# A change to a kernel

A Trainium2 kernel in raw Bass. Each change is traced through the code before it is run; then its result is given, and at the end why.

## The inputs

From the reference program:

~~~python
D_MODEL = 1024
BATCH = 1
SEQ = 256
DEPTH = 4
N_MIXERS = 3
N_MLA_LAYERS = (DEPTH + 2) // 3
N_SWA_LAYERS = (DEPTH + 1) // 3
N_FOX_LAYERS = DEPTH // 3
BLOCK = 128
NEG_INF = -1e30
RMS_EPS = 1e-6
LN_EPS = 1e-5
DEEPNORM_ALPHA = (2 * DEPTH) ** 0.25
DEEPNORM_BETA = (8 * DEPTH) ** -0.25
MLA_HEADS = 16
MLA_NOPE_DIM = 64
MLA_ROPE_DIM = 32
MLA_V_DIM = 64
MLA_Q_RANK = 384
MLA_KV_RANK = 256
ROPE_THETA = 10000.0
MLA_WIDTH = MLA_HEADS * MLA_V_DIM
MLA_IN = MLA_Q_RANK + MLA_KV_RANK + MLA_ROPE_DIM + MLA_WIDTH
SWA_Q_HEADS = 16
SWA_KV_HEADS = 4
SWA_GROUP = SWA_Q_HEADS // SWA_KV_HEADS
SWA_HEAD_DIM = 64
WINDOW = 128
SWA_WIDTH = SWA_Q_HEADS * SWA_HEAD_DIM
SWA_KV_WIDTH = SWA_KV_HEADS * SWA_HEAD_DIM
SWA_IN = 2 * SWA_WIDTH + 2 * SWA_KV_WIDTH
FOX_HEADS = 16
FOX_HEAD_DIM = 64
FOX_WIDTH = FOX_HEADS * FOX_HEAD_DIM
FOX_IN = 4 * FOX_WIDTH + FOX_HEADS
DEPTH_2 = 1
POOL_WINDOWS = (2, 4, 8, 16)
POOL_GROUPS = len(POOL_WINDOWS)
POOL_WIDTH = D_MODEL // 2
EPS = 1e-6
def setup_inputs(seed=0):
    out = dict(first_inputs(seed))
    for name, value in second_inputs(seed + 1).items():
        if name != "x":
            out[name + "_2"] = value
    return out
def setup_inputs(seed=0):
    import zlib
    import numpy as np
    out = dict(_drawn_inputs(seed))
    spreads = {}
    factors = {'mla_q_norm': 8.0,
     'mla_kv_norm': 8.0,
     'swa_sinks': 8.0,
     'b_ada_2': 4.449,
     'norm_mix_g_2': 8.0,
     'pool_scale_2': 3.227,
     'norm_ffn_g_2': 23.878,
     'norm_final_g_2': 7.813}
    for name, (base, spread) in spreads.items():
        noise = np.random.default_rng([zlib.crc32(name.encode()), seed]).standard_normal(out[name].shape)
        drawn = base * np.exp(spread * noise) if base else spread * noise
        out[name] = jnp.asarray(drawn.astype(out[name].dtype))
    for name, factor in factors.items():
        out[name] = (out[name] * factor).astype(out[name].dtype)
    return out
~~~

## The kernel

This version passes the check below. Parts that the changes do not touch are left out, as marked.

~~~python
import concourse.bass as bass
import numpy as np
from concourse import mybir
from contextlib import ExitStack
F32 = mybir.dt.float32
F32R = mybir.dt.float32r
U32 = mybir.dt.uint32
ALU = mybir.AluOpType
ACT = mybir.ActivationFunctionType
AX = mybir.AxisListType
P = 128
S = 256
B = S // P
D = 1024
KD = D // P
DEPTH = 4
# ... lines 17 to 19 left out
NEG = -1e30
HEADS = 16
HD = 64
Q_RANK, KV_RANK, ROPE = 384, 256, 32
MLA_DK = HD + ROPE
MLA_IN = Q_RANK + KV_RANK + ROPE + D
LATENT = Q_RANK + KV_RANK
MLA_GATE = LATENT + ROPE
SWA_KV = 4
SWA_GROUP = HEADS // SWA_KV
# ... lines 30 to 38 left out
TOPK = 16
HK = PEER_HEADS * TOPK
COLS = 512
CK = 4
CHUNK = CK * COLS
PIECE = CHUNK // 2
PACE = 15
PK = CK // 2
RAW = 2
RING = 4
PAIRS = 2
ADA_UNITS = 6 * D // COLS // DEPTH
ARENA = NKEYS * S
X_TOK = 22528
REST = X_TOK + B * D
KEPT = [("ident", P), ("iota", NKEYS), ("zeros", P)]
TABLES = KEPT + [("causal", 384), ("dist", 384), ("ones", S),
                 ("mcos", 32), ("msin", 32), ("bcos", 16), ("bsin", 16), ("headrow", HEADS)]
KEPT_W = sum(n for _, n in KEPT)
TABLE_W = sum(n for _, n in TABLES)
# ... lines 59 to 65 left out
    own = np.where(j <= i, 0.0, NEG)
# ... lines 67 to 82 left out
    rows = np.zeros((P, 2, S), np.float32)
# ... lines 84 to 95 left out
class Unit:
    def __init__(self, plan, kind, dst, how, ktiles=KD, cols=COLS, pieces=0, k0=0, col0=0, tiles=4, width=P, pair=None):
        self.kind, self.dst, self.how = kind, dst, how
        self.ktiles, self.cols, self.pieces, self.k0, self.col0 = ktiles, cols, pieces, k0, col0
# ... lines 100 to 105 stand in the diff
        self.fulls = (plan[-1].fulls if plan else 0) + (pieces == 0)
        self.part_count = []
        for engine, _ in how:
            engines = ("act", "dve") if engine == "both" else (engine,)
            for e in engines:
                self.count[e] += 1
            self.part_count.append({e: self.count[e] for e in engines})
        plan.append(self)
# ... lines 114 to 117 left out
def build(nc, x_in, stream, table_in, bands_in, ln_in, mla_norm_in, sinks_in, wf_in, bf_in, c_in, bada_in, g2_in,
          pool_w_in, pool_scale_in, aug_in, keys_in, x_spill, mod_rows, out):
    n_chunks = stream.shape[0]
    with ExitStack() as ctx:
        def sb(name, shape, dt=F32):
            return ctx.enter_context(nc.sbuf_tensor(name, shape, dt))
        def sem(name):
            return ctx.enter_context(nc.semaphore(name))
        raw = sb("raw", [P, RAW, CHUNK])
# ... lines 127 to 130 left out
        arena = sb("arena", [P, ARENA])
# ... lines 132 to 141 left out
        sink_exp = sb("sink_exp", [P, 4, 2])
        sink = sb("sink", [P, HEADS])
        wf = sb("wf", [P, KD, HEADS])
# ... lines 145 to 152 stand in the diff
            names = [n for n, _ in TABLES]
            a = sum(n for _, n in TABLES[:names.index(name)])
            n = dict(TABLES)[name]
            if a < KEPT_W:
                return kept[:, a:a + n]
            return arena[:, REST + a - KEPT_W:REST + a - KEPT_W + n]
        def cut(at, *dims):
            n = int(np.prod(dims))
            v = arena[:, at:at + n]
            if len(dims) == 1:
                return v
            names = "abc"[:len(dims)]
            spec = {names[k]: dims[k] for k in range(1, len(dims))}
            return v.rearrange(f"p ({' '.join(names)}) -> p {' '.join(names)}", **spec)
        def bank_of(unit, part):
            return banks[:, 2 * unit.pair + part, :]
# ... lines 169 to 171 left out
        gain = cut(31232, D)
        mla = dict(h=cut(0, B, MLA_IN), q=cut(3392, B, HEADS * MLA_DK), kv=cut(6464, B, HEADS * 2 * HD),
                   k=cut(10560, B, HEADS * MLA_DK), qT=cut(13632, HEADS, S), kT=cut(17728, HEADS, S),
                   o=cut(10560, B, D), tmp=cut(27200, 4, HEADS, 16), g=cut(28224, LATENT))
        attn = dict(qT=cut(0, KD, S), kT=cut(2048, KD, S), v=cut(4096, B, D), gate=cut(6144, B, D),
# ... lines 177 to 183 stand in the diff
                    tmp=cut(27136, 4, MOBA_HEADS, 8), ps=cut(27392, PG),
                    bands=cut(29184, B, PG, S))
        peer = dict(h=cut(6144, B, D), qT=cut(8192, 2 * PEER_HEADS, S), keys=cut(12288, 2 * PEER_HEADS * NKEYS),
# ... lines 187 to 200 left out
        plan = []
        def turn_units(dstT, tiles, width=P, how=COPY2, t_at=0):
            found = []
            for t0 in range(0, tiles, 4):
                n = min(4, tiles - t0)
                cuts = [(t_at + t0, t_at + t0 + min(n, 2))] + ([(t_at + t0 + 2, t_at + t0 + n)] if n > 2 else [])
                dst = [cut if dstT is None else dstT[0:width, cut[0]:cut[1]] for cut in cuts]
                found.append(Unit(plan, "turn", dst, how[:len(dst)], col0=t0, tiles=n, width=width))
# ... lines 209 to 211 left out
        def token_units(dst, width, how=COPY2, pieces=4, **k):
            return [Unit(plan, "token", [dst[:, b, c:min(c + COLS, width)] for b in range(B)], how,
                         cols=min(COLS, width - c), pieces=pieces, **k) for c in range(0, width, COLS)]
        def feature_units(dst, tiles, how=COPY2):
            return [Unit(plan, "feature", [dst[:, t:t + 2], dst[:, t + 2:t + 4]], how, pieces=4) for t in range(0, tiles, 4)]
# ... lines 217 to 225 stand in the diff
            L = dict(kind=kind, l=l)
            L["xT"] = split_turn_units(KD)
            if kind == "mla":
                L["w_in"] = token_units(mla["h"], MLA_IN)
                L["cT"] = split_turn_units(5)
                L["q_up"] = token_units(mla["q"], HEADS * MLA_DK, ktiles=3, pieces=2)
# ... lines 232 to 244 stand in the diff
                L["f"] = [Unit(plan, "own", [forget[:, 0]], [("dve", "add_bias")])]
# ... lines 246 to 254 stand in the diff
        M["u"] = token_units(moba["u"], AW)
        M["q"] = token_units(moba["q"], AW)
# ... lines 257 to 276 left out
        kept_loaded = sem("kept_loaded")
        x_loaded, tables_loaded, ln_loaded, norm_loaded = sem("x_loaded"), sem("tables_loaded"), sem("ln_loaded"), sem("norm_loaded")
        spilled, keys_loaded, end_loaded = sem("spilled"), sem("keys_loaded"), sem("end_loaded")
        piece_hi, piece_lo, hidden_hi, hidden_lo = sem("piece_hi"), sem("piece_lo"), sem("hidden_hi"), sem("hidden_lo")
        fox_loaded, moba_loaded, g2_loaded, aug_loaded = sem("fox_loaded"), sem("moba_loaded"), sem("g2_loaded"), sem("aug_loaded")
        chunk_landed = [sem(f"chunk_landed{s}") for s in range(RAW)]
        piece_used, unit_full = sem("piece_used"), sem("unit_full")
        evac_act, evac_dve = sem("evac_act"), sem("evac_dve")
        x_ready, x_half, h_half = sem("x_ready"), sem("x_half"), sem("h_half")
        ln_used = sem("ln_used")
        dve_order, act_order = sem("dve_order"), sem("act_order")
        var_ready, dev_ready = sem("var_ready"), sem("dev_ready")
        squares_ready, latent_ready, gate_silu = sem("squares_ready"), sem("latent_ready"), sem("gate_silu")
        q_roped, k_roped, k_built = sem("q_roped"), sem("k_roped"), sem("k_built")
        scores_full, scores_taken, max_ready = sem("scores_full"), sem("scores_taken"), sem("max_ready")
        probs_ready, probsT_full, probsT_ready = sem("probs_ready"), sem("probsT_full"), sem("probsT_ready")
# ... lines 293 to 300 stand in the diff
        wf_split = sem("wf_split")
        key_matched = sem("key_matched")
        hot_ready, g_full, g_taken = sem("hot_ready"), sem("g_full"), sem("g_taken")
        rms_ready, stored = sem("rms_ready"), sem("stored")
        evac_sem = {"act": evac_act, "dve": evac_dve}
        def wait_full(eng, unit):
            if unit.pieces:
                eng.wait_ge(piece_used, unit.pieces_done)
            else:
                eng.wait_ge(unit_full, unit.fulls)
        def wait_put(eng, units):
            for e in ("act", "dve"):
                counts = [part[e] for u in units for part in u.part_count if e in part]
# ... lines 314 to 320 stand in the diff
        @block.sync
# ... lines 322 to 333 stand in the diff
                sp.dma_start(out[b * P:(b + 1) * P, :], y_end[:, b]).then_inc(stored, 16)
            sp.wait_ge(stored, 16 * B)
        @block.gpsimd
        def _(pool):
            def load(dst, src, signal):
                pool.dma_start(dst, src).then_inc(signal, 16)
            def rows(src):
                return src.partition_broadcast(P)
            load(c_col[:, :], c_in, c_loaded)
            load(mla["g"], rows(mla_norm_in[0]), norm_loaded)
            load(ln_gb.rearrange("p a n -> p (a n)"), rows(ln_in[0]), ln_loaded)
# ... lines 345 to 362 stand in the diff
                if l == 0:
# ... lines 364 to 376 stand in the diff
            load(peer["keys"], keys_in, keys_loaded)
            pool.wait_ge(x_ready, DEPTH + 1)
# ... lines 379 to 383 left out
            load(final_gain, rows(g2_in[2]), end_loaded)
        @block.tensor
# ... lines 386 to 393 stand in the diff
                return [w[:, s].rearrange("p (k n) -> p k n", n=COLS) for w in (w_hi, w_lo)]
            def drop_piece(mm):
                piece[0] += 1
                mm.then_inc(piece_used, 1)
            def parts_product(out, stationary, moving, first, last, **k):
                pe.matmul(out, stationary[0], moving[0], start=first, stop=False, **k)
                pe.matmul(out, stationary[0], moving[1], start=False, stop=False, **k)
                return pe.matmul(out, stationary[1], moving[0], start=False, stop=last, **k)
            def project(unit, late=()):
# ... lines 403 to 405 left out
                for _ in range(unit.pieces):
# ... lines 407 to 409 left out
                    for kt in range(min(PK, unit.ktiles - k)):
# ... lines 411 to 421 left out
                        else:
# ... lines 423 to 425 left out
                            for b in range(B):
                                mm = parts_product(two[1][:, b * 256:(b + 1) * 256],
# ... lines 428 to 431 left out
            def turn(unit, src):
                bank_free(unit)
                for t in range(unit.tiles):
                    for b in range(B):
                        c = (unit.col0 + t) * unit.width
                        mm = pe.transpose(bank_of(unit, t // 2)[0:unit.width, (t % 2) * S + b * P:(t % 2) * S + (b + 1) * P],
# ... lines 438 to 454 stand in the diff
                    if g >= 2:
                        pe.wait_ge(scores_taken, g - 1)
# ... lines 457 to 460 left out
                    for cols, qb, n in (((0, P), 0, P), ((P, 3 * P), 1, 2 * P)):
                        mm = pe.matmul(bank[:, cols[0]:cols[1]], qh[:, qb * P:(qb + 1) * P], kh[:, 0:n],
# ... lines 463 to 467 left out
                    mm.then_inc(scores_full, 1)
                def turn_probs(h):
# ... lines 470 to 475 left out
                    mm.then_inc(probsT_full, 1)
                def outputs(h):
                    g = g0 + h
                    pe.wait_ge(probsT_ready, g + 1)
                    if g >= 1:
                        pe.wait_ge(out_taken, g)
# ... lines 482 to 485 left out
                    pe.matmul(o[:, HD:2 * HD], pt[:, 2 * P:3 * P], v(h, 1), start=False, stop=True,
                              skip_group_check=True).then_inc(out_full, 1)
# ... lines 488 to 495 stand in the diff
                        outputs(i - 2)
                heads_done[0] += heads
            pe.wait_ge(x_loaded, 16)
            pe.wait_ge(kept_loaded, 16)
            for L in layers:
# ... lines 501 to 506 left out
                if L["kind"] == "mla":
# ... lines 508 to 518 left out
                    pe.wait_ge(k_built, l // 3 + 1)
                    for u in L["kT"]:
# ... lines 521 to 538 stand in the diff
                        project(u, L["xT"][1:] if i == 0 else ())
                    pe.wait_ge(wf_split, 1)
                    unit = L["f"][0]
                    bank_free(unit)
                    for k in range(KD):
                        mm = parts_product(bank_of(unit, 0)[0:HEADS, 0:S], [wf_hi[:, k], wf_lo[:, k]], [xT_hi[:, k], xT_lo[:, k]],
                                           k == 0, k == KD - 1)
# ... lines 546 to 562 stand in the diff
            wait_put(pe, M["hT"][0:1])
            for i, u in enumerate(M["u"] + M["q"] + M["k"] + M["v"] + M["gates"]):
# ... lines 565 to 567 left out
            pe.wait_ge(moba_loaded, 48)
            wait_put(pe, M["u"])
            for g in range(PG):
                for b in range(B):
                    mm = pe.matmul(bank_of(unit, g // 2)[:, (g % 2) * S:(g % 2 + 1) * S], moba["u"][:, b, g * P:(g + 1) * P],
                                   moba["bands"][:, b, g], start=(g % 2 == 0 and b == 0), stop=(b == B - 1), skip_group_check=True)
            mm.then_inc(unit_full, 1)
# ... lines 575 to 580 left out
            mm.then_inc(unit_full, 1)
# ... lines 582 to 591 left out
            pe.wait_ge(out_taken, heads_done[0])
# ... lines 593 to 600 left out
            pe.wait_ge(merged_ready, 1)
# ... lines 602 to 614 left out
            for j4, u in enumerate(E["scores"]):
# ... lines 616 to 621 left out
                mm.then_inc(unit_full, 1)
            assert piece[0] == FIRST_U and FIRST_U % RING == 0
            def first_table(j, s):
                pe.wait_ge(piece_lo, FIRST_U + j + s + 1)
# ... lines 626 to 629 left out
                mm.then_inc(piece_used, 1)
            def gates(m, s):
# ... lines 632 to 636 left out
                mm.then_inc(g_full, 1)
            def second_table(j, s):
                pe.wait_ge(piece_lo, FIRST_V + j + s + 1)
# ... lines 640 to 645 left out
                mm.then_inc(piece_used, 1)
# ... lines 647 to 651 left out
            pe.wait_ge(out_taken, heads_done[0])
            pe.wait_ge(probsT_ready, heads_done[0])
# ... lines 654 to 672 left out
        def _(act):
            order = [0]
            def link(ins):
                order[0] += 1
# ... lines 677 to 690 stand in the diff
                evacuate_only(unit)
                split_ahead(unit.pieces_done)
            def evacuate_only(unit):
                for part, (engine, how) in enumerate(unit.how):
                    if engine == "dve":
                        continue
                    wait_full(act, unit)
                    dst = unit.dst[part]
                    if how == "split":
                        dst = xT_hi[:, dst[0]:dst[1]]
                    if how == "pool_scale":
                        act.wait_ge(moba_loaded, 48)
                        for t in range(2):
                            ins = act.activation(xT_hi[:, dst[0] + t], bank_of(unit, part)[:, t * S:(t + 1) * S], ACT.Copy,
                                                 scale=moba["ps"][:, dst[0] + t:dst[0] + t + 1])
                        ins.then_inc(evac_act, 1)
                        continue
                    n = int(np.prod(dst.shape[1:]))
                    src = bank_of(unit, part)[0:dst.shape[0], 0:n]
                    if len(dst.shape) == 3:
                        src = src.rearrange("p (a n) -> p a n", a=dst.shape[1])
                    if how == "scaled":
                        act.activation(dst, src, ACT.Copy, scale=HD ** -0.5).then_inc(evac_act, 1)
                        continue
# ... lines 715 to 723 stand in the diff
                        act.wait_ge(max_ready, g + 1)
                        if g >= 2:
                            act.wait_ge(probsT_full, g - 1)
                        if g >= 4:
                            act.wait_ge(out_taken, g - 3)
                        if kind == "swa":
                            act.activation(sink_exp[:, g % 4], neg_max[:, g % 4], ACT.Exp, bias=sink[:, i:i + 1])
                        for b, (lo, hi) in enumerate(((0, P), (P, 3 * P))):
                            ins = act.activation(probs[:, g % 2, lo:hi], s_sb[:, g % 2, lo:hi], ACT.Exp,
                                                 bias=neg_max[:, g % 4, b:b + 1], accum_out=row_sum[:, g % 4, b:b + 1])
                        ins.then_inc(probs_ready, 1)
                    if i >= 1:
                        g = g0 + i - 1
                        act.wait_ge(probsT_full, g + 1)
# ... lines 738 to 745 stand in the diff
                act.activation(small[:, 0:B], src, ACT.Sqrt, bias=small[:, eps:eps + 1], scale=scale).then_inc(dev_ready, 1)
            root = 0
            act.wait_ge(eps_ready, 1)
            for L in layers:
# ... lines 750 to 752 left out
                if L["kind"] == "mla":
# ... lines 754 to 761 left out
                    act.activation(small[:, 14:16], small[:, 10:12], ACT.Sqrt, bias=small[:, 5:6],
                                   scale=1.0 / KV_RANK).then_inc(squares_ready, 1)
# ... lines 764 to 767 left out
                    if l == 0:
                        act.wait_ge(c_loaded, 16)
                        act.activation(c_col[:, :], c_col[:, :], ACT.Silu).then_inc(c_silu, 1)
# ... lines 771 to 776 left out
                    ins.then_inc(k_built, 1)
# ... lines 778 to 780 left out
                    act.activation(mla["h"][:, :, MLA_GATE:], mla["h"][:, :, MLA_GATE:], ACT.Silu).then_inc(gate_silu, 1)
# ... lines 782 to 785 left out
                else:
                    for u in L["q"]:
                        evacuate(u)
                    act.wait_ge(f_abs, 1)
                    link(act.activation(forget[:, 2], forget[:, 1], ACT.Exp, scale=-1.0))
# ... lines 791 to 801 stand in the diff
                    if b == 0:
                        link(ins)
                link(ins)
                act.activation(small[:, 0:B], small[:, 8:8 + B], ACT.Sqrt, bias=small[:, 5:6], scale=1.0 / D).then_inc(dev_ready, 1)
            act.wait_ge(x_ready, DEPTH)
# ... lines 807 to 812 left out
            act.wait_ge(x_ready, DEPTH + 1)
# ... lines 814 to 856 left out
            act.wait_ge(x_ready, DEPTH + 2)
            for b in range(B):
                link(act.activation(y_end[:, b], x_end[:, b], ACT.Square, accum_out=small[:, 8 + b:9 + b]))
            act.activation(small[:, 0:B], small[:, 8:8 + B], ACT.Sqrt, bias=small[:, 5:6], scale=1.0 / D).then_inc(dev_ready, 1)
        @block.vector
        def _(dve):
            order = [0]
            def link(ins):
                order[0] += 1
                ins.then_inc(dve_order, 1)
                dve.wait_ge(dve_order, order[0])
            def note(ins):
                order[0] += 1
                ins.then_inc(dve_order, 1)
            def settle():
                dve.wait_ge(dve_order, order[0])
            done = [0]
            def split_rest(s):
                dve.tensor_tensor(w_lo[:, s], raw[:, s // 2, (s % 2) * PIECE:(s % 2 + 1) * PIECE], w_hi[:, s].bitcast(F32),
                                  ALU.subtract).then_inc(piece_lo, 1)
            def split_next():
                dve.wait_ge(piece_hi, done[0] + 1)
                split_rest(done[0] % RING)
                done[0] += 1
            def split_ahead(pieces):
                while done[0] < pieces + RING:
                    split_next()
# ... lines 884 to 887 left out
            def evacuate_only(unit):
                for part, (engine, how) in enumerate(unit.how):
# ... lines 890 to 894 left out
                    if engine == "both":
# ... lines 896 to 900 left out
                        else:
                            dve.wait_ge(moba_loaded, 48)
# ... lines 903 to 906 left out
                        ins.then_inc(evac_dve, 1)
                        continue
                    n = int(np.prod(dst.shape[1:]))
                    src = bank[0:dst.shape[0], 0:n]
                    if len(dst.shape) == 3:
                        src = src.rearrange("p (a n) -> p a n", a=dst.shape[1])
                    if how == "copy":
                        ins = dve.tensor_copy(dst, src)
                    elif how == "scaled":
                        ins = dve.tensor_scalar(dst, src, HD ** -0.5, None, ALU.mult)
                    elif how == "residual":
# ... lines 918 to 927 stand in the diff
                    elif how == "gate_attn":
                        dve.wait_ge(evac_dve, unit.part_count[part]["dve"] - 1)
                        c = D + unit.col0 * COLS
                        link(dve.tensor_tensor(gated[:, 0], src, moba["gates"][:, part, c:c + COLS], ALU.mult))
                        ins = dve.tensor_tensor(dst, dst, gated[:, 0], ALU.add)
                    elif how == "gate1":
                        dve.wait_ge(evac_dve, unit.part_count[part]["dve"] - 1)
                        link(dve.tensor_tensor(gated[:, 0], src, moba["mod"][:, 2, unit.col0:unit.col0 + COLS], ALU.mult))
# ... lines 936 to 946 stand in the diff
                    r = HD * (h % 2)
                    dve.tensor_scalar(attn["aug"][r:r + 48, h % 2], aug[r:r + 48, 0], const("headrow")[r:r + 48, h:h + 1], None,
                                      ALU.mult).then_inc(aug_ready, 1)
                def scale_mask(h):
# ... lines 951 to 964 left out
                    ins.then_inc(scores_taken, 1)
# ... lines 966 to 972 left out
                def normalise(h):
# ... lines 974 to 980 left out
                    for b in range(B):
                        src = banks[:, 7, b * HD:(b + 1) * HD]
                        if gate is None:
                            ins = dve.tensor_scalar(o[:, b, h * HD:(h + 1) * HD], src, r[:, b:b + 1], None, ALU.mult)
                        else:
                            ins = dve.scalar_tensor_tensor(out=o[:, b, h * HD:(h + 1) * HD], in0=src, scalar=r[:, b:b + 1],
                                                           in1=gate[:, b, h * HD:(h + 1) * HD], op0=ALU.mult, op1=ALU.mult)
                    ins.then_inc(out_taken, 1)
                if kind == "fox":
                    head_rows(0)
                for i in range(heads + 2):
                    if i < heads:
# ... lines 993 to 1002 stand in the diff
                note(dve.tensor_tensor(tmp[1], x2, sin, ALU.mult))
                note(dve.tensor_tensor(tmp[2], x2, cos, ALU.mult))
                link(dve.tensor_tensor(tmp[3], x1, sin, ALU.mult))
                note(dve.tensor_tensor(x1, tmp[0], tmp[1], ALU.subtract))
                ins = dve.tensor_tensor(x2, tmp[2], tmp[3], ALU.add)
# ... lines 1008 to 1015 left out
            def layer_norm(l):
# ... lines 1017 to 1026 left out
                ins.then_inc(var_ready, 1)
# ... lines 1028 to 1044 left out
            def modulate(h, gain, scale, shift):
# ... lines 1046 to 1056 left out
                dve.sem_inc(h_ready, 1)
            dve.memset(small[:, 4:5], LN_EPS)
            dve.memset(small[:, 5:6], RMS_EPS).then_inc(eps_ready, 1)
            for L in layers:
# ... lines 1061 to 1063 left out
                if L["kind"] == "mla":
# ... lines 1065 to 1076 left out
                    dve.wait_ge(tables_loaded, 16)
# ... lines 1078 to 1090 left out
                               q_roped if b == B - 1 else None)
                    for u in L["kv_up"]:
                        evacuate(u)
# ... lines 1094 to 1113 stand in the diff
                    wait_put(dve, L["f"])
                    z, t = forget[:, 0], forget[:, 1]
                    link(dve.tensor_scalar(t, z, -1.0, None, ALU.mult))
# ... lines 1117 to 1122 left out
                    link(dve.tensor_tensor_scan(t, const("ones")[0:HEADS], z, 0.0, ALU.mult, ALU.add))
                    dve.wait_ge(aug_loaded, 16)
                    for r in (0, HD):
                        note(dve.tensor_scalar(aug[r + 32:r + 32 + HEADS, 0], t, 8.0, None, ALU.mult))
# ... lines 1127 to 1133 stand in the diff
            dve.wait_ge(mod_loaded, 16)
            dve.wait_ge(g2_loaded, 16)
            modulate(moba["h"], gain, moba["mod"][:, 1], moba["mod"][:, 0])
# ... lines 1137 to 1155 left out
            dve.wait_ge(probs_ready, heads_done[0])
            for u in M["attn"]:
                evacuate(u)
            wait_put(dve, M["attn"])
            dve.sem_inc(merged_ready, 1)
            for u in M["mT"] + M["out"]:
                evacuate(u)
# ... lines 1163 to 1168 stand in the diff
            wait_put(dve, E["scores"])
            dve.wait_ge(spilled, 16)
            dve.wait_ge(kept_loaded, 16)
# ... lines 1172 to 1312 left out
    chunks = []
# ... lines 1314 to 1335 left out
    heads = [8 * (i // 4) + 4 * f + i % 4 for i in range(8) for f in range(2)]
# ... lines 1337 to 1381 left out
    mod_rows = nc.dram_tensor("mod_rows", (1, 6 * D), F32, kind="Internal").ap()
# ... lines 1383 to 1385 left out
~~~

## The check

Each version is built for the chip and then run in the instruction-level simulator with its race detector on. The run must end, and the outputs must be finite and agree with the reference within bounds. A version can fail by a data race, a semaphore race, a deadlock, NaN or inf, wrong values, a read of memory that it has not written, or a refusal by the build. The simulator fills memory that was never written with NaN and refuses most reads of bytes that still belong to an earlier tile.

## Change 1, to the kernel above

~~~diff
--- before.py
+++ after.py
@@ -100,6 +100,8 @@
         self.tiles, self.width = tiles, width
         self.n = len(plan)
         self.pair = self.n % PAIRS if pair is None else pair
+        same = [u for u in plan if u.pair == self.pair]
+        self.before = same[-1] if same else None
         last = plan[-1].count if plan else {"act": 0, "dve": 0}
         self.count = dict(last)
         self.pieces_done = (plan[-1].pieces_done if plan else 0) + pieces
@@ -145,8 +147,6 @@
         wf_hi = sb("wf_hi", [P, KD, HEADS], F32R)
         wf_lo = sb("wf_lo", [P, KD, HEADS], F32R)
         c_col = sb("c_col", [P, KD])
-        c_hi = sb("c_hi", [P, KD], F32R)
-        c_lo = sb("c_lo", [P, KD], F32R)
         bf = sb("bf", [HEADS, 1])
         banks = ctx.enter_context(nc.psum_tensor("banks", [P, 8, COLS], F32))
         def const(name):
@@ -177,7 +177,7 @@
                     o=cut(8192, B, D), aug=cut(13056, 2, S))
         aug = cut(13568, 2, S)
         forget = cut(10240, 3, S)[0:HEADS]
-        mod_row = cut(26112, 2, COLS)
+        ada_sum = [cut(21824, COLS), cut(32256, COLS), cut(26624, COLS)]
         moba = dict(mod=cut(0, 6, D), h=cut(6144, B, D), u=cut(8192, B, AW), q=cut(9216, B, AW), k=cut(10240, B, AW),
                     v=cut(11264, B, AW), gates=cut(12288, B, 2 * D), qT=cut(16384, 4, S), kT=cut(17408, 4, S),
                     o=cut(18432, B, AW), diffT=cut(20480, PG, S), m=cut(6144, B, D), pw=cut(26112, PG, P),
@@ -217,9 +217,9 @@
         def residual_units():
             return [Unit(plan, "token", [x_tok[:, b, c:c + COLS] for b in range(B)],
                          [("dve", "residual")] * 2, pieces=4) for c in range(0, D, COLS)]
-        def ada_units(l):
-            return [Unit(plan, "own", [mod_row[0:1, n % 2]], [("dve", "add")], pieces=KD // PK)
-                    for n in range(ADA_UNITS * l, ADA_UNITS * (l + 1))]
+        def ada_units():
+            return [Unit(plan, "own", [t[0:1] for t in ada_sum[0:2]], [("act", "copy")] * 2, pair=2),
+                    Unit(plan, "own", [ada_sum[2][0:1]], [("act", "copy")], pair=3)]
         layers = []
         for l in range(DEPTH):
             kind = ("mla", "swa", "fox")[l % 3]
@@ -232,13 +232,11 @@
                 L["kv_up"] = token_units(mla["kv"], 2 * D, ktiles=2, pieces=1, k0=3)
                 L["qT"] = turn_units(mla["qT"], HEADS, MLA_DK)
                 L["kT"] = turn_units(mla["kT"], HEADS, MLA_DK)
-                L["ada"] = ada_units(l)
                 L["oT"] = split_turn_units(KD)
             elif kind == "swa":
                 L["q"] = feature_units(attn["qT"], KD, [("act", "scaled"), ("dve", "scaled")])
                 L["kv"] = [Unit(plan, "mixed", [attn["kT"][:, 0:2], attn["v"][:, :, 0:256]], COPY2, pieces=4)]
                 L["gate"] = token_units(attn["gate"], D, SILU2)
-                L["ada"] = ada_units(l)
                 L["oT"] = split_turn_units(KD)
             else:
                 L["q"] = feature_units(attn["qT"], KD)
@@ -246,9 +244,10 @@
                 L["k"] = feature_units(attn["kT"], KD)
                 L["v"] = token_units(attn["v"], D)
                 L["gate"] = token_units(attn["gate"], D, SILU2)
-                L["ada"] = ada_units(l)
                 L["oT"] = split_turn_units(KD)
+            L["chunks"] = (plan[-1].pieces_done - (layers[-1]["out"][-1].pieces_done if layers else 0)) // 2
             L["out"] = residual_units()
+            L["ada"] = ada_units()
             layers.append(L)
         M = dict(kind="moba", l=DEPTH)
         M["hT"] = split_turn_units(KD)
@@ -293,8 +292,9 @@
         out_full, out_taken = sem("out_full"), sem("out_taken")
         f_abs, f_exp, aug_ready = sem("f_abs"), sem("f_exp"), sem("aug_ready")
         c_loaded, mod_stored, mod_loaded = sem("c_loaded"), sem("mod_stored"), sem("mod_loaded")
-        bada_loaded = [sem(f"bada_loaded{s}") for s in range(2)]
-        c_silu, c_rep, h_ready, merged_ready = sem("c_silu"), sem("c_rep"), sem("h_ready"), sem("merged_ready")
+        bada_loaded, sum_cleared, ada_used = sem("bada_loaded"), sem("sum_cleared"), sem("ada_used")
+        ada_summed = sem("ada_summed")
+        c_silu, h_ready, merged_ready = sem("c_silu"), sem("h_ready"), sem("merged_ready")
         eps_ready = sem("eps_ready")
         shifted_ready, exp_ready, pick_ready = sem("shifted_ready"), sem("exp_ready"), sem("pick_ready")
         a_taken = sem("a_taken")
@@ -314,7 +314,9 @@
                 if counts:
                     eng.wait_ge(evac_sem[e], max(counts))
         block = ctx.enter_context(nc.Block())
-        n_pieces = 2 * n_chunks
+        ADA_CHUNKS = ADA_UNITS * KD // CK
+        ADA_LANDED = 16 * DEPTH * ADA_CHUNKS // RAW
+        n_pieces = 2 * (n_chunks - DEPTH * ADA_CHUNKS)
         FIRST_U = n_pieces - 2 * NKEYS
         FIRST_V = n_pieces - NKEYS
         HALF = NKEYS // 2
@@ -322,12 +324,30 @@
         def _(sp):
             sp.dma_start(x_tok, x_in.rearrange("(b p) d -> p b d", p=P)).then_inc(x_loaded, 16)
             sp.dma_start(kept[:, :], table_in[:, 0:KEPT_W]).then_inc(kept_loaded, 16)
-            for s in range(RAW):
-                sp.dma_start(raw[:, s], stream[s]).then_inc(chunk_landed[s], 16)
-            sp.dma_start(arena[:, REST:REST + TABLE_W - KEPT_W], table_in[:, KEPT_W:]).then_inc(tables_loaded, 16)
-            with sp.Fori(1, n_chunks // RAW) as turn:
+            split, summed, at = 0, 0, 0
+            freed = []
+            for L in layers:
+                first_ada = at + L["chunks"]
+                out_chunks = [first_ada + ADA_CHUNKS + n for n in range(2 * D // COLS)]
+                weights = list(range(at, first_ada)) + out_chunks[0:RING // PK]
+                order = [("split", n) for n in weights] + [("sum", first_ada + n) for n in range(ADA_CHUNKS)]
+                order += [("split", n) for n in out_chunks[RING // PK:]]
+                at = out_chunks[-1] + 1
+                for use, n in order:
+                    if len(freed) >= RAW:
+                        sp.wait_ge(*freed[-RAW])
+                    sp.dma_start(raw[:, len(freed) % RAW], stream[n]).then_inc(chunk_landed[len(freed) % RAW], 16)
+                    if use == "split":
+                        split += 2
+                        freed.append((piece_lo, split))
+                    else:
+                        summed += 1
+                        freed.append((ada_used, summed))
+                    if len(freed) == RAW:
+                        sp.dma_start(arena[:, REST:REST + TABLE_W - KEPT_W], table_in[:, KEPT_W:]).then_inc(tables_loaded, 16)
+            with sp.Fori(at // RAW, n_chunks // RAW) as turn:
                 for s in range(RAW):
-                    sp.wait_ge(piece_lo, 2 * RAW * turn - 2 * RAW + 2 * s + 2)
+                    sp.wait_ge(piece_lo, 2 * RAW * turn - 2 * RAW + 2 * s + 2 - 2 * DEPTH * ADA_CHUNKS)
                     sp.dma_start(raw[:, s], stream[RAW * turn + s]).then_inc(chunk_landed[s], 16)
             for b in range(B):
                 sp.wait_ge(rms_ready, b + 1)
@@ -345,18 +365,24 @@
             load(sink[:, :], rows(sinks_in), fox_loaded)
             load(wf[:, :, :], wf_in, fox_loaded)
             load(bf[:, :], bf_in, fox_loaded)
-            def load_bias(n):
-                load(mod_row[0:1, n % 2], bada_in[:, n * COLS:(n + 1) * COLS], bada_loaded[n % 2])
-            for n in range(2):
-                load_bias(n)
             for l in range(DEPTH):
-                for i, u in enumerate(layers[l]["ada"]):
+                for i in range(ADA_UNITS):
                     n = ADA_UNITS * l + i
-                    wait_put(pool, [u])
-                    pool.dma_start(mod_rows[:, n * COLS:(n + 1) * COLS], mod_row[0:1, n % 2]).then_inc(mod_stored, 16)
-                    pool.wait_ge(mod_stored, 16 * (n + 1))
-                    if n + 2 < ADA_UNITS * DEPTH:
-                        load_bias(n + 2)
+                    if l:
+                        pool.wait_ge(mod_stored, 16 * ADA_UNITS * l)
+                    pool.memset(ada_sum[i], 0.0).then_inc(sum_cleared, 1)
+                    pool.wait_ge(sum_cleared, n + 1)
+                    load(ada_sum[i][0:1], bada_in[:, n * COLS:(n + 1) * COLS], bada_loaded)
+                if l == DEPTH - 1:
+                    pool.wait_ge(out_taken, DEPTH * HEADS)
+                    load(moba["mod"][:, 0:3].rearrange("p a n -> p (a n)"), rows(mod_rows[0, 0:3 * D]), mod_loaded)
+                    load(gain, rows(g2_in[0]), g2_loaded)
+                    load(moba["pw"], pool_w_in, moba_loaded)
+                    load(moba["ps"], pool_scale_in, moba_loaded)
+                for i in range(ADA_UNITS):
+                    n = ADA_UNITS * l + i
+                    wait_put(pool, [layers[l]["ada"][i // 2]])
+                    pool.dma_start(mod_rows[:, n * COLS:(n + 1) * COLS], ada_sum[i][0:1]).then_inc(mod_stored, 16)
                 if l < DEPTH - 1:
                     pool.wait_ge(ln_used, l + 1)
                     load(ln_gb.rearrange("p a n -> p (a n)"), rows(ln_in[l + 1]), ln_loaded)
@@ -364,13 +390,10 @@
                     load(aug.rearrange("p a n -> p (a n)"), aug_in, aug_loaded)
                 if l == DEPTH - 2:
                     load(mla["g"], rows(mla_norm_in[1]), norm_loaded)
-            pool.wait_ge(out_taken, DEPTH * HEADS)
-            load(moba["mod"].rearrange("p a n -> p (a n)"), rows(mod_rows[0]), mod_loaded)
-            load(gain, rows(g2_in[0]), g2_loaded)
-            load(moba["pw"], pool_w_in, moba_loaded)
-            load(moba["ps"], pool_scale_in, moba_loaded)
             pool.wait_ge(ln_used, DEPTH)
             load(moba["bands"].rearrange("p a b n -> p (a b n)"), bands_in, moba_loaded)
+            pool.wait_ge(mod_stored, 16 * DEPTH * ADA_UNITS)
+            load(moba["mod"][:, 3:6].rearrange("p a n -> p (a n)"), rows(mod_rows[0, 3 * D:]), mod_loaded)
             pool.wait_ge(h_ready, 1)
             load(gain, rows(g2_in[1]), g2_loaded)
             pool.wait_ge(merged_ready, 1)
@@ -386,8 +409,8 @@
         def _(pe):
             piece = [0]
             def bank_free(unit):
-                if unit.n >= PAIRS and unit.pair < PAIRS:
-                    wait_put(pe, [plan[unit.n - PAIRS]])
+                if unit.before is not None and unit.pair < PAIRS:
+                    wait_put(pe, [unit.before])
             def take_piece():
                 pe.wait_ge(piece_lo, piece[0] + 1)
                 s = piece[0] % RING
@@ -438,17 +461,31 @@
                                           src[:, b, c:c + unit.width], ident)
                 mm.then_inc(unit_full, 1)
             heads_done = [0]
-            def ada_piece(units, i):
-                u, first = units[i // (KD // PK)], i % (KD // PK) * PK
-                if first == 0:
-                    pe.wait_ge(c_rep, 1)
-                    bank_free(u)
-                w = take_piece()
-                for k in range(first, first + PK):
-                    mm = parts_product(bank_of(u, 0), [c[:, k:k + 1].broadcast_to([P, P]) for c in (c_hi, c_lo)],
-                                       [x[:, k % PK] for x in w], k == 0, k == KD - 1)
-                drop_piece(mm)
-            def attention(heads, q, k, v, fox=False, ada=()):
+            landed_place, place = [], 0
+            for L in layers:
+                landed_place += [place + L["chunks"] + RING // PK + n for n in range(ADA_CHUNKS)]
+                place += L["chunks"] + ADA_CHUNKS + 2 * D // COLS
+            summed = [0]
+            def ada_chunk(i):
+                n, place = summed[0], landed_place[summed[0]]
+                if n == 0:
+                    pe.wait_ge(c_silu, 1)
+                pe.wait_ge(chunk_landed[place % RAW], 16 * (place // RAW + 1))
+                for j in range(CK):
+                    k = i % (KD // CK) * CK + j
+                    mm = pe.matmul(banks[32 * j:32 * (j + 1), i // (KD // CK)], c_col[:, k:k + 1].broadcast_to([P, 32]),
+                                   raw[:, place % RAW, j * COLS:(j + 1) * COLS], start=(k < CK), stop=(k >= KD - CK),
+                                   tile_position=(0, 32 * j), skip_group_check=True)
+                summed[0] += 1
+                mm.then_inc(ada_used, 1)
+            def ada_rows(l):
+                pe.wait_ge(ada_summed, ADA_UNITS * (l + 1))
+                pe.wait_ge(out_taken, heads_done[0])
+                for i in range(ADA_UNITS):
+                    mm = pe.matmul(banks[:, 4 + i], const("ones")[:, 0:P], ada_sum[i], start=True, stop=True)
+                    if i:
+                        mm.then_inc(unit_full, 1)
+            def attention(heads, q, k, v, fox=False, ada=0):
                 g0 = heads_done[0]
                 def scores(h):
                     g = g0 + h
@@ -488,8 +525,8 @@
                 for i in range(heads + 2):
                     if i < heads:
                         scores(i)
-                    if i < len(ada) * KD // PK:
-                        ada_piece(ada, i)
+                    if i % 2 == 1 and i // 2 < ada:
+                        ada_chunk(i // 2)
                     if 1 <= i <= heads:
                         turn_probs(i - 1)
                     if i >= 2:
@@ -521,18 +558,18 @@
                         turn(u, mla["k"])
                     wait_put(pe, L["qT"] + L["kT"])
                     attention(HEADS, lambda h: mla["qT"][0:MLA_DK, h], lambda h: mla["kT"][0:MLA_DK, h],
-                              lambda h, b: mla["kv"][:, b, 2 * HD * h + HD:2 * HD * (h + 1)], ada=L["ada"])
+                              lambda h, b: mla["kv"][:, b, 2 * HD * h + HD:2 * HD * (h + 1)], ada=ADA_CHUNKS)
                     o = mla["o"]
                 elif L["kind"] == "swa":
                     for i, u in enumerate(L["q"] + L["kv"] + L["gate"]):
                         project(u, L["xT"][1:] if i == 0 else ())
-                    wait_put(pe, L["q"] + L["kv"])
+                    wait_put(pe, L["q"] + L["kv"] + L["gate"])
                     def half(h):
                         return HD * (h // SWA_GROUP % 2)
                     attention(HEADS,
                               lambda h: attn["qT"][half(h):half(h) + HD, h // 8 * 4 + h % 4],
                               lambda h: attn["kT"][half(h):half(h) + HD, h // 8],
-                              lambda h, b: attn["v"][:, b, HD * (h // SWA_GROUP):HD * (h // SWA_GROUP + 1)], ada=L["ada"])
+                              lambda h, b: attn["v"][:, b, HD * (h // SWA_GROUP):HD * (h // SWA_GROUP + 1)], ada=ADA_CHUNKS)
                     o = attn["o"]
                 else:
                     for i, u in enumerate(L["q"]):
@@ -546,17 +583,19 @@
                     mm.then_inc(unit_full, 1)
                     for u in L["k"] + L["v"] + L["gate"]:
                         project(u)
-                    wait_put(pe, L["q"] + L["k"] + L["v"])
+                    wait_put(pe, L["q"] + L["k"] + L["v"] + L["gate"])
                     attention(HEADS, lambda h: attn["qT"][HD * (h % 2):HD * (h % 2 + 1), h // 2],
                               lambda h: attn["kT"][HD * (h % 2):HD * (h % 2 + 1), h // 2],
-                              lambda h, b: attn["v"][:, b, HD * h:HD * (h + 1)], fox=True, ada=L["ada"])
+                              lambda h, b: attn["v"][:, b, HD * h:HD * (h + 1)], fox=True, ada=ADA_CHUNKS)
                     o = attn["o"]
                 pe.wait_ge(out_taken, heads_done[0])
+                pe.wait_ge(ada_summed, ADA_UNITS * (l + 1))
                 for u in L["oT"]:
                     turn(u, o)
                 wait_put(pe, L["oT"][0:1])
                 for i, u in enumerate(L["out"]):
                     project(u, L["oT"][1:] if i == 0 else ())
+                ada_rows(l)
             for c, u in enumerate(M["hT"]):
                 pe.wait_ge(h_half, c + 1)
                 turn(u, moba["h"])
@@ -677,14 +716,15 @@
                 ins.then_inc(act_order, 1)
                 act.wait_ge(act_order, order[0])
             done = [0]
-            def split_piece(p, s):
-                act.wait_ge(chunk_landed[s // 2], 4 * p + 16)
+            def split_piece(p, s, ada_landed=ADA_LANDED):
+                act.wait_ge(chunk_landed[s // 2], 4 * p + 16 + ada_landed)
                 act.activation(w_hi[:, s], raw[:, s // 2, (s % 2) * PIECE:(s % 2 + 1) * PIECE], ACT.Copy).then_inc(piece_hi, 1)
             def split_ahead(pieces):
                 while done[0] < pieces + RING:
                     if done[0] >= RING:
                         act.wait_ge(piece_used, done[0] - RING + 1)
-                    split_piece(done[0] // RING * RING, done[0] % RING)
+                    earlier = sum(done[0] >= L["out"][0].pieces_done - L["out"][0].pieces + RING for L in layers)
+                    split_piece(done[0] // RING * RING, done[0] % RING, earlier * ADA_LANDED // DEPTH)
                     done[0] += 1
             def evacuate(unit):
                 split_ahead(unit.pieces_done - 1)
@@ -715,9 +755,8 @@
                     fn = {"copy": ACT.Copy, "split": ACT.Copy, "silu": ACT.Silu, "sigmoid": ACT.Sigmoid}[how]
                     act.activation(dst, src, fn).then_inc(evac_act, 1)
             heads_done = [0]
-            def attention(heads, kind, ada=()):
+            def attention(heads, kind):
                 g0 = heads_done[0]
-                before = ada[0].pieces_done - KD // PK if ada else 0
                 for i in range(heads + 1):
                     if i < heads:
                         g = g0 + i
@@ -738,8 +777,6 @@
                         if g >= 2:
                             act.wait_ge(out_full, g - 1)
                         act.activation(probsT[:, g % 2], banks[:, 6, 0:384], ACT.Copy).then_inc(probsT_ready, 1)
-                    if 1 <= i <= len(ada) * KD // PK:
-                        split_ahead(before + i)
                 heads_done[0] += heads
             def deviation(n, scale, eps, src):
                 act.wait_ge(var_ready, n)
@@ -791,11 +828,13 @@
                     act.activation(forget[:, 2], forget[:, 2], ACT.Ln, bias=1.0).then_inc(f_exp, 1)
                     for u in L["k"] + L["v"] + L["gate"]:
                         evacuate(u)
-                attention(HEADS, L["kind"], L["ada"])
+                attention(HEADS, L["kind"])
                 for u in L["oT"] + L["out"]:
                     evacuate(u)
                 root += 1
                 deviation(root, 1.0, 4, mean_var[:, :, 1])
+                for u in L["ada"]:
+                    evacuate_only(u)
             def mean_square(x):
                 for b in range(B):
                     ins = act.activation(moba["h"][:, b], x[:, b], ACT.Square, accum_out=small[:, 8 + b:9 + b])
@@ -918,10 +957,6 @@
                         ins = dve.scalar_tensor_tensor(out=dst, in0=dst, scalar=ALPHA, in1=src, op0=ALU.mult, op1=ALU.add)
                     elif how == "add_bias":
                         ins = dve.tensor_scalar(dst, src, bf[:, 0:1], None, ALU.add)
-                    elif how == "add":
-                        dve.wait_ge(bada_loaded[biases[0] % 2], 16 * (biases[0] // 2 + 1))
-                        biases[0] += 1
-                        ins = dve.tensor_tensor(dst, src, dst, ALU.add)
                     elif how == "gate_pool":
                         c = unit.col0 * COLS
                         ins = dve.tensor_tensor(dst, src, moba["gates"][:, part, c:c + COLS], ALU.mult)
@@ -936,11 +971,15 @@
                         ins = dve.tensor_tensor(dst, dst, gated[:, 0], ALU.add)
                     ins.then_inc(evac_dve, 1)
             heads_done = [0]
-            biases = [0]
             gated = s_sb[:, :, :].rearrange("p a n -> p (a n)")[:, 0:COLS].unsqueeze(1)
-            def attention(heads, kind, scale, o, gate, ada=()):
+            def ada_unit(n):
+                dve.wait_ge(ada_used, 2 * n + 2)
+                dve.wait_ge(bada_loaded, 16 * ADA_UNITS * (n // ADA_UNITS + 1))
+                t = ada_sum[n % ADA_UNITS]
+                dve.scalar_tensor_tensor(out=t, in0=banks[:, n % ADA_UNITS], scalar=1.0 / 32, in1=t, op0=ALU.mult,
+                                         op1=ALU.add).then_inc(ada_summed, 1)
+            def attention(heads, kind, scale, o, gate, ada=None):
                 g0 = heads_done[0]
-                before = ada[0].pieces_done - KD // PK if ada else 0
                 def head_rows(h):
                     if h >= 2:
                         dve.wait_ge(scores_full, g0 + h - 1)
@@ -993,10 +1032,8 @@
                         scale_mask(i)
                     if i >= 2:
                         normalise(i - 2)
-                    if 2 <= i <= len(ada) * KD // PK + 1:
-                        split_ahead(before + i - 1)
-                        if (i - 1) % (KD // PK) == 0:
-                            evacuate_only(ada[(i - 1) // (KD // PK) - 1])
+                    if ada is not None and i % 4 == 0 and 1 <= i // 4 <= ADA_UNITS:
+                        ada_unit(ADA_UNITS * ada + i // 4 - 1)
                 heads_done[0] += heads
             def rotate(x1, x2, cos, sin, tmp, last):
                 note(dve.tensor_tensor(tmp[0], x1, cos, ALU.mult))
@@ -1094,20 +1131,17 @@
                     for u in L["qT"] + L["kT"]:
                         evacuate(u)
                     if l == 0:
-                        dve.wait_ge(c_silu, 1)
-                        link(dve.tensor_copy(c_hi[:, :], c_col[:, :]))
-                        dve.tensor_tensor(c_lo[:, :], c_col[:, :], c_hi[:, :].bitcast(F32), ALU.subtract).then_inc(c_rep, 1)
                         dve.wait_ge(fox_loaded, 48)
                         note(dve.tensor_scalar(neg_sink[:, :], sink[:, :], -1.0, None, ALU.mult))
                         link(dve.tensor_copy(wf_hi[:, :, :], wf[:, :, :]))
                         dve.tensor_tensor(wf_lo[:, :, :], wf[:, :, :], wf_hi[:, :, :].bitcast(F32), ALU.subtract).then_inc(wf_split, 1)
                     dve.wait_ge(gate_silu, l // 3 + 1)
-                    attention(HEADS, "mla", float(MLA_DK ** -0.5), mla["o"], mla["h"][:, :, MLA_GATE:], L["ada"])
+                    attention(HEADS, "mla", float(MLA_DK ** -0.5), mla["o"], mla["h"][:, :, MLA_GATE:], l)
                 elif L["kind"] == "swa":
                     for u in L["q"] + L["kv"] + L["gate"]:
                         evacuate(u)
                     wait_put(dve, L["gate"])
-                    attention(HEADS, "swa", HD ** -0.5, attn["o"], attn["gate"], L["ada"])
+                    attention(HEADS, "swa", HD ** -0.5, attn["o"], attn["gate"], l)
                 else:
                     for u in L["q"] + L["f"]:
                         evacuate(u)
@@ -1127,7 +1161,7 @@
                         note(dve.tensor_scalar(aug[r:r + HEADS, 1], t, -8.0, None, ALU.mult))
                     wait_put(dve, L["gate"])
                     settle()
-                    attention(HEADS, "fox", HD ** -0.5, attn["o"], attn["gate"], L["ada"])
+                    attention(HEADS, "fox", HD ** -0.5, attn["o"], attn["gate"], l)
                 for u in L["oT"]:
                     evacuate(u)
                 layer_norm(l)
@@ -1163,6 +1197,7 @@
             wait_put(dve, M["out"])
             dve.sem_inc(x_ready, 1)
             dve.wait_ge(g2_loaded, 32)
+            dve.wait_ge(mod_loaded, 32)
             modulate(peer["h"], gain, moba["mod"][:, 4], moba["mod"][:, 3])
             for u in E["hT"] + E["q"] + E["scores"]:
                 evacuate(u)
~~~

### Trace

1. Hunks in order.
- `Unit`: adds `before`, the last planned unit of the same pair.
- `c_hi`, `c_lo` removed; `mod_row` becomes three `ada_sum` cuts of the arena.
- `ada_units`: two "own" units, pairs 2 and 3, evacuated by ACT, now planned after `out`; `L["chunks"]` is new.
- Semaphores: `bada_loaded` single; `sum_cleared`, `ada_used`, `ada_summed` new; `c_rep` gone.
- Piece counts exclude ada; the SP load loop is unrolled over the layers.
- Pool: memset plus bias into `ada_sum`, `mod` loaded in two halves on `mod_loaded`.
- PE: `ada_chunk` into banks 0-2 straight from `raw`, `ada_rows` into banks 4-6, added gate waits.
- ACT: `split_piece` offset, ada evacuation after `deviation`.
- DVE: `ada_unit`, and a second `mod_loaded` wait.

2. Space for `ada_sum`. The cuts are 21824..22336, 32256..32768 and 26624..27136. Neighbours: `mla["kT"]` ends at 17728+4096=21824, and x_tok starts at 22528. `gain` ends at 32256. The tables run 24576..25712. `bands` fits before `gain` only for PG at most 4, so `pw` ends at 26624 and `diffT` at 21504. `moba["tmp"]` starts at 27136. NKEYS is not printed; 128 gives an arena of 32768, an exact fit. No overlap appears among the printed cuts.

3. Stream order. ADA_UNITS=3, ADA_CHUNKS=6. Layer pieces before `out`: mla 16+6+4=26 (13 chunks), swa 8+4+8=20 (10), fox 32 (16). `out` takes 8 pieces, or 4 chunks. Layer 0 loads split chunks 0..12, then two out chunks at places 13 and 14, sums at places 15..20, and two more out chunks at 21 and 22. PE's `landed_place` starts at 0+13+2=15, which agrees. The next layer starts at 23, also what `place` holds. Six is even, so raw-slot parity for split pieces is kept.

4. ACT's landing count. ADA_LANDED=16·4·6/2=192, hence 48 per layer, three landings per slot. `earlier` turns to 1 at piece 26+4=30, the third out chunk, which is the first loaded after the sums. Piece 30 lies in slot 1 (30%4=2), with p=28: 112+16+48=176, or 11 landings. Place 21 is slot 1's eleventh use (places 1,3,..,21). It agrees.

5. End of the unrolled part: 23+20+26+23=92, so `Fori` starts at 46. First wait: 184-4+2-48=134. Place 90 is split chunk 66, freed at 134. It agrees.

6. Can the ring stall in attention? Before it, ACT and DVE have split to pieces_done+RING=30, so SP's waits for piece_lo 28 and 30 pass and sums 0 and 1 land. Sum 2 waits for `ada_used` 1, given by PE at i=1. Last trip: chunk 5 at i=11. DVE's units at i=4, 8, 12 wait for `ada_used` 2, 4, 6, signalled at PE's i=3, 7, 11. PE needs only earlier DVE heads for those, so no cycle forms.

7. Accumulation. Chunk i writes bank i//2, quadrant j. For even i each quadrant's matmul starts; for odd i it accumulates. Could one quadrant's start clear another? The Trainium skill's PSUM page makes the zero region the bank times the quadrants written, so no. Output partition 32j matches column tile 32j. Each of 32 partitions holds the same sum; DVE scales by 1/32 and adds a tile whose row 0 is the bias and whose rest is zero. A ones product over 128 partitions gives the full sum plus one bias. The contents of the ones table on every partition are in left-out lines.

8. Banks 0-2 before attention: mla waits for qT and kT, the last units planned; swa and fox now wait for gate too. Afterwards `pe.wait_ge(ada_summed, ADA_UNITS * (l + 1))` comes before oT. DVE reads bank n%3 only after its second chunk, while PE writes the next bank. This closes.

9. Banks 4-6. `ada_rows` waits for all `out_taken`, so scores and transposed probabilities are consumed. Its second and third matmuls raise `unit_full`, in plan order after `out`. ACT evacuates banks 4,5 and then 6 in the same order. The next layer's scores follow PE waits for later cumulative `evac_act` counts. `bank_free` uses `before`, so the inserted pair 2 and 3 units do not hide an earlier user.

10. `ada_sum` lifetime. The memset waits for all earlier `mod_stored`; the bias DMA waits for `sum_cleared`; DVE waits for 16·3·(l+1) on `bada_loaded`, the total issued so far, so three loads in flight are harmless. ACT's overwrite of row 0 follows PE's read through `unit_full`, and the store follows `wait_put`. `c_col` is guarded by `c_silu`. These close.

11. `mod` halves. The first load takes rows 0..3071, stored by layers 0 and 1; the pool has waited for `mod_stored` 144 and `out_taken` 64, so DRAM and the old `mla["h"]` are safe. The second is issued after `ln_used` 4, the bands load and `mod_stored` 192. Both signal `mod_loaded`.

12. Question: can `dve.wait_ge(mod_loaded, 16)` be met by the second load's increments? DVE reaches that wait after the layer loop. The second load needs `ln_used` 4, raised from layer 3's norm before that wait, and the last stores, which depend on PE and ACT's ada evacuation. Neither chain includes completion of the first `mod` load: the pool never waits on `mod_loaded`, and no printed consumer of the first half precedes the second issue. So both loads can be outstanding with DVE waiting for 16.

13. Does the shared pool queue order them? The Trainium skill's DMA page says SWDGE posts 16 separate increments per DMA and that two DMAs in flight on one semaphore can satisfy a wait before the first has landed. It asks for one semaphore per in-flight slot. A value of 16 can therefore mix both loads, and `modulate` would read `mod[:, 1]` and `mod[:, 0]` without proof they landed. Contrast `g2_loaded`: its second load stands behind `h_ready`, after DVE's wait for 16. The later `mod_loaded` 32 is a total and is sound.

14. Other partial waits: `moba_loaded` 48 covers three loads; `mod_stored` waits are totals; `chunk_landed` gets its next load only after the slot is freed. None shares the fault.

15. Weighing. Counts, banks, ring and arithmetic close. The one fault is the wait for 16 on `mod_loaded` with two unordered loads behind it. In time the first load will probably finish far earlier, so values would likely be right and no deadlock follows; what remains is a semaphore wait that different increments can meet. The forecast is a semaphore race, with doubt only over whether same-queue loads count as ordered.

Verdict before the run: it fails with a semaphore race (chance of passing: 27 in 100).

### Result

The version passed the check. It also gave the right result on a Trainium2 chip.

## Why change 1 passed

A near version was refused by the build:

~~~text
ValueError: I-291: Engine Pool is invalid for TensorScalarPtr instruction. Must be DVE. A scalar_tensor_tensor runs only on the Vector engine (DVE), and the compiler refuses the program. Use nc.vector.scalar_tensor_tensor
  line 1412, in kernel: build(nc, out=out[0], x_spill=x_spill, mod_rows=mod_rows, **args)
  line 355, in build: @block.gpsimd
  line 389, in _: ins = pool.scalar_tensor_tensor(out=ada_sum[i], in0=raw[:, place % RAW, k % CK * COLS:(k % CK + 1) * COLS],
~~~

From that version to this one (the hunks that bear on the fault; 9 others are left out):

~~~diff
--- before.py
+++ after.py
@@ -370,30 +366,12 @@
             load(wf[:, :, :], wf_in, fox_loaded)
             load(bf[:, :], bf_in, fox_loaded)
-            pool.wait_ge(c_silu, 1)
             for l in range(DEPTH):
                 for i in range(ADA_UNITS):
                     n = ADA_UNITS * l + i
                     if l:
-                        pool.wait_ge(mod_stored, 16 * (n - ADA_UNITS + 1))
+                        pool.wait_ge(mod_stored, 16 * ADA_UNITS * l)
                     pool.memset(ada_sum[i], 0.0).then_inc(sum_cleared, 1)
                     pool.wait_ge(sum_cleared, n + 1)
                     load(ada_sum[i][0:1], bada_in[:, n * COLS:(n + 1) * COLS], bada_loaded)
-                for i in range(ADA_UNITS):
-                    n = ADA_UNITS * l + i
-                    pool.wait_ge(bada_loaded, 16 * ADA_UNITS * (l + 1))
-                    for k in range(KD):
-                        chunk = 2 * n + k // CK
-                        place = landed_place[chunk]
-                        if k % CK == 0:
-                            pool.wait_ge(chunk_landed[place % RAW], 16 * (place // RAW + 1))
-                        ins = pool.scalar_tensor_tensor(out=ada_sum[i], in0=raw[:, place % RAW, k % CK * COLS:(k % CK + 1) * COLS],
-                                                        scalar=c_col[:, k:k + 1], in1=ada_sum[i], op0=ALU.mult, op1=ALU.add)
-                        if k % CK == CK - 1:
-                            ins.then_inc(ada_used, 1)
-                            pool.wait_ge(ada_used, chunk + 1)
-                        else:
-                            ins.then_inc(pool_order, 1)
-                            terms[0] += 1
-                            pool.wait_ge(pool_order, terms[0])
                 if l == DEPTH - 1:
                     pool.wait_ge(out_taken, DEPTH * HEADS)
@@ -484,6 +462,23 @@
                 mm.then_inc(unit_full, 1)
             heads_done = [0]
+            landed_place, place = [], 0
+            for L in layers:
+                landed_place += [place + L["chunks"] + RING // PK + n for n in range(ADA_CHUNKS)]
+                place += L["chunks"] + ADA_CHUNKS + 2 * D // COLS
+            summed = [0]
+            def ada_chunk(i):
+                n, place = summed[0], landed_place[summed[0]]
+                if n == 0:
+                    pe.wait_ge(c_silu, 1)
+                pe.wait_ge(chunk_landed[place % RAW], 16 * (place // RAW + 1))
+                for j in range(CK):
+                    k = i % (KD // CK) * CK + j
+                    mm = pe.matmul(banks[32 * j:32 * (j + 1), i // (KD // CK)], c_col[:, k:k + 1].broadcast_to([P, 32]),
+                                   raw[:, place % RAW, j * COLS:(j + 1) * COLS], start=(k < CK), stop=(k >= KD - CK),
+                                   tile_position=(0, 32 * j), skip_group_check=True)
+                summed[0] += 1
+                mm.then_inc(ada_used, 1)
             def ada_rows(l):
-                pe.wait_ge(ada_used, ADA_CHUNKS * (l + 1))
+                pe.wait_ge(ada_summed, ADA_UNITS * (l + 1))
                 pe.wait_ge(out_taken, heads_done[0])
                 for i in range(ADA_UNITS):
@@ -573,5 +570,5 @@
                               lambda h: attn["qT"][half(h):half(h) + HD, h // 8 * 4 + h % 4],
                               lambda h: attn["kT"][half(h):half(h) + HD, h // 8],
-                              lambda h, b: attn["v"][:, b, HD * (h // SWA_GROUP):HD * (h // SWA_GROUP + 1)])
+                              lambda h, b: attn["v"][:, b, HD * (h // SWA_GROUP):HD * (h // SWA_GROUP + 1)], ada=ADA_CHUNKS)
                     o = attn["o"]
                 else:
@@ -587,10 +584,11 @@
                     for u in L["k"] + L["v"] + L["gate"]:
                         project(u)
-                    wait_put(pe, L["q"] + L["k"] + L["v"])
+                    wait_put(pe, L["q"] + L["k"] + L["v"] + L["gate"])
                     attention(HEADS, lambda h: attn["qT"][HD * (h % 2):HD * (h % 2 + 1), h // 2],
                               lambda h: attn["kT"][HD * (h % 2):HD * (h % 2 + 1), h // 2],
-                              lambda h, b: attn["v"][:, b, HD * h:HD * (h + 1)], fox=True)
+                              lambda h, b: attn["v"][:, b, HD * h:HD * (h + 1)], fox=True, ada=ADA_CHUNKS)
                     o = attn["o"]
                 pe.wait_ge(out_taken, heads_done[0])
+                pe.wait_ge(ada_summed, ADA_UNITS * (l + 1))
                 for u in L["oT"]:
                     turn(u, o)
@@ -975,5 +973,11 @@
             heads_done = [0]
             gated = s_sb[:, :, :].rearrange("p a n -> p (a n)")[:, 0:COLS].unsqueeze(1)
-            def attention(heads, kind, scale, o, gate):
+            def ada_unit(n):
+                dve.wait_ge(ada_used, 2 * n + 2)
+                dve.wait_ge(bada_loaded, 16 * ADA_UNITS * (n // ADA_UNITS + 1))
+                t = ada_sum[n % ADA_UNITS]
+                dve.scalar_tensor_tensor(out=t, in0=banks[:, n % ADA_UNITS], scalar=1.0 / 32, in1=t, op0=ALU.mult,
+                                         op1=ALU.add).then_inc(ada_summed, 1)
+            def attention(heads, kind, scale, o, gate, ada=None):
                 g0 = heads_done[0]
                 def head_rows(h):
~~~

The easiest place to break is a wait met by a partial count: `dve.wait_ge(mod_loaded, 16)`, with two loads on `mod_loaded`. The line that keeps it right is `pool.wait_ge(mod_stored, 16 * DEPTH * ADA_UNITS)` before the second load. Layer 3's three stores follow the first load on the Pool queue. By the Trainium skill's DMA page, on SWDGE all 16 engines post the +1, and each is a strongly ordered write that lands after every earlier write of its engine. So `mod_stored` at 192 includes the first load's data and its increments, and 16 can come only from that load. How the race detector models this is not printed.

The near version's message guards another place, engine legality: `scalar_tensor_tensor` runs only on DVE. It issued `pool.scalar_tensor_tensor` over `raw`. Here PE forms the products in `ada_chunk`, and `dve.scalar_tensor_tensor(out=t, in0=banks[:, n % ADA_UNITS]` adds the bias with a single PSUM input, which the PSUM page allows. Moving the work to PSUM comes with bank guards: `dve.wait_ge(ada_used, 2 * n + 2)`, `pe.wait_ge(ada_summed, ADA_UNITS * (l + 1))` and the gate units added to `wait_put`. Dropping those guards is not run.

The trace in hindsight. Step 12 went wrong: "Neither chain includes completion of the first `mod` load". It looked only for a pool wait on `mod_loaded` or a consumer of the first half. The printed pool order is first load, three layer 3 stores, `pool.wait_ge(mod_stored, 16 * DEPTH * ADA_UNITS)`, second load. Step 13 cited the warning about two DMAs sharing a semaphore but left out the strongly ordered increment on the same page; with all 16 SWDGE engines posting, the wait for 192 proves the first load landed. So the two loads are not outstanding together, and step 15's semaphore race falls.

The counts in steps 3 to 6 and 11 hold on recount. Step 8 closes the bank order but no step asked whether the moved `scalar_tensor_tensor` is legal on its engine, the very thing the near version failed; it is on DVE with one PSUM input. The trace named no second fault.

To carry over. When two SWDGE loads share a semaphore and a wait takes the first one's count, check whether the second load's increments are ordered after that wait, or after the first load's increments, as when the issuer, before the second load, waits for the full count of a later DMA on the same Pool queue. When a compute instruction is given to an engine, check that this engine accepts it.
